# Placement of the partial-sum matmul for the layer-norm mean around the last tile of the two mixer output projections

A Trainium2 kernel in raw Bass, reviewed for correctness before it was run.

## The reference

~~~python
import math
import jax, jax.numpy as jnp
from jax import lax
import numpy as np
D_MODEL = 1024
BATCH = 1
SEQ = 256
DEPTH = 2
DEC_BATCH = 8
DEC_SEQ = 1
PAST_LEN = 2048
PAGE_SIZE = 128
N_EVEN = (DEPTH + 1) // 2
N_ODD = DEPTH // 2
MIX_WIDTH = D_MODEL
HG_HEADS = 4
HG_DK = 128
HG_DV = MIX_WIDTH // 2 // HG_HEADS
GLA_HEADS = 4
GLA_DV = MIX_WIDTH // 2 // GLA_HEADS
GLA_DK = GLA_DV // 2
GLA_RANK = 16
GLA_GATE_NORM = 16.0
ML_HEADS = 4
ML_DV = MIX_WIDTH // ML_HEADS
ML_DK = ML_DV // 2
CONV_W = 4
ML_QK = 2 * ML_HEADS * ML_DK
D_FF_DENSE = 2816
D_FF_EXPERT = 3584
N_EXPERTS = 8
TOP_K = 2
CHUNK = 64
EPS = 1e-5
ALPHA = (2.0 * DEPTH) ** 0.25
BETA = (8.0 * DEPTH) ** -0.25
EVEN_WIDTHS = (HG_HEADS * HG_DK, HG_HEADS * HG_DK, HG_HEADS * HG_DV, HG_HEADS * HG_DV,
               GLA_HEADS * GLA_DK, GLA_HEADS * GLA_DK, GLA_HEADS * GLA_DV, GLA_HEADS * GLA_DV,
               GLA_RANK)
EVEN_IN = (2 * HG_HEADS * HG_DK + 2 * HG_HEADS * HG_DV + 2 * GLA_HEADS * GLA_DK
           + 2 * GLA_HEADS * GLA_DV + GLA_RANK)
ODD_WIDTHS = (ML_QK, ML_HEADS * ML_DV, ML_HEADS * ML_DV, 2 * ML_HEADS)
ODD_IN = ML_QK + 2 * ML_HEADS * ML_DV + 2 * ML_HEADS
kernel_name = "hgrn2_gla_mlstm_moe_decoder_step"
F32 = jnp.float32
def _split(z, widths):
    out, start = [], 0
    for w in widths:
        out.append(z[..., start:start + w])
        start += w
    return out
def _layernorm(x, g, b):
    xf = x.astype(F32)
    mu = jnp.mean(xf, -1, keepdims=True)
    var = jnp.mean(jnp.square(xf - mu), -1, keepdims=True)
    return ((xf - mu) * lax.rsqrt(var + EPS) * g.astype(F32) + b.astype(F32)).astype(x.dtype)
def _rms_swish_gate(o, gate, w):
    bsz, L, H, dv = o.shape
    o = o * lax.rsqrt(jnp.mean(jnp.square(o), -1, keepdims=True) + EPS) * w.astype(F32)
    return (o * jax.nn.silu(gate.reshape(bsz, L, H, dv))).reshape(bsz, L, H * dv)
def _to_chunks(t, nc, cs):
    bsz = t.shape[0]
    return jnp.moveaxis(t.reshape(bsz, nc, cs, *t.shape[2:]), 1, 0)
def _gated_linear_attention(q, k, v, log_a, s0):
    bsz, L, H, _ = q.shape
    cs = math.gcd(L, CHUNK)
    nc = L // cs
    causal = jnp.tril(jnp.ones((cs, cs), dtype=bool))
    def step(s, inp):
        qc, kc, vc, gc = inp
        bc = jnp.cumsum(gc, axis=1)
        o_inter = jnp.einsum('bthk,bhkv->bthv', qc * jnp.exp(bc), s)
        log_d = bc[:, :, None] - bc[:, None, :]
        decay = jnp.exp(jnp.where(causal[None, :, :, None, None], log_d, -jnp.inf))
        scores = jnp.einsum('bthk,bshk,btshk->btsh', qc, kc, decay)
        o = o_inter + jnp.einsum('btsh,bshv->bthv', scores, vc)
        b_last = bc[:, -1]
        s_new = (jnp.exp(b_last)[..., None] * s
                 + jnp.einsum('bshk,bshv->bhkv', kc * jnp.exp(b_last[:, None] - bc), vc))
        return s_new, o
    xs = tuple(_to_chunks(t, nc, cs) for t in (q, k, v, log_a))
    s_fin, o = lax.scan(step, s0.astype(F32), xs)
    o = jnp.moveaxis(o, 0, 1).reshape(bsz, L, H, v.shape[-1])
    return o, s_fin.astype(s0.dtype)
def _mlstm(q, k, v, ig, lf, C0, n0, m0):
    bsz, L, H, _ = q.shape
    cs = math.gcd(L, CHUNK)
    nc = L // cs
    causal = jnp.tril(jnp.ones((cs, cs), dtype=bool))
    def step(carry, inp):
        C, n, m = carry
        qc, kc, vc, ic, fc = inp
        b = jnp.cumsum(fc, axis=1)
        log_d = b[:, :, None, :] - b[:, None, :, :] + ic[:, None, :, :]
        log_d = jnp.where(causal[None, :, :, None], log_d, -jnp.inf)
        log_prev = b + m[:, None, :]
        m_t = jnp.maximum(jnp.max(log_d, axis=2), log_prev)
        d = jnp.exp(log_d - m_t[:, :, None, :])
        w_prev = jnp.exp(log_prev - m_t)
        scores = jnp.einsum('bthk,bshk->btsh', qc, kc) * d
        num = (jnp.einsum('btsh,bshv->bthv', scores, vc)
               + w_prev[..., None] * jnp.einsum('bthk,bhkv->bthv', qc, C))
        den = jnp.sum(scores, axis=2) + w_prev * jnp.einsum('bthk,bhk->bth', qc, n)
        h = num / jnp.maximum(jnp.abs(den), jnp.exp(-m_t))[..., None]
        m_new = m_t[:, -1]
        w_c = jnp.exp(b[:, -1] + m - m_new)
        w_s = jnp.exp(b[:, -1:, :] - b + ic - m_new[:, None, :])
        C_new = w_c[..., None, None] * C + jnp.einsum('bsh,bshk,bshv->bhkv', w_s, kc, vc)
        n_new = w_c[..., None] * n + jnp.einsum('bsh,bshk->bhk', w_s, kc)
        return (C_new, n_new, m_new), h
    xs = tuple(_to_chunks(t, nc, cs) for t in (q, k, v, ig, lf))
    (C, n, m), h = lax.scan(step, (C0.astype(F32), n0.astype(F32), m0.astype(F32)), xs)
    h = jnp.moveaxis(h, 0, 1).reshape(bsz, L, H, v.shape[-1])
    return h, C.astype(C0.dtype), n.astype(n0.dtype), m.astype(m0.dtype)
def _even_mixer(x, s_hg, s_gla, w_in, lb, w_gk, b_gk, gn_hg, gn_gla, w_out):
    bsz, L, _ = x.shape
    z = (x @ w_in).astype(F32)
    hq, hf, hi, hg, gq, gk, gv, gg, gr = _split(z, EVEN_WIDTHS)
    heads = lambda t, h: t.reshape(bsz, L, h, -1)
    f = lb + (1.0 - lb) * jax.nn.sigmoid(hf)
    one_minus_f = (1.0 - lb) * jax.nn.sigmoid(-hf)
    o_hg, s_hg_new = _gated_linear_attention(
        heads(jax.nn.silu(hq), HG_HEADS), heads(one_minus_f, HG_HEADS),
        heads(hi, HG_HEADS), heads(jnp.log(f), HG_HEADS), s_hg)
    log_a = jax.nn.log_sigmoid(gr @ w_gk.astype(F32) + b_gk.astype(F32)) / GLA_GATE_NORM
    o_gla, s_gla_new = _gated_linear_attention(
        heads(gq * GLA_DK ** -0.5, GLA_HEADS), heads(gk, GLA_HEADS),
        heads(gv, GLA_HEADS), heads(log_a, GLA_HEADS), s_gla)
    y = jnp.concatenate([_rms_swish_gate(o_hg, hg, gn_hg), _rms_swish_gate(o_gla, gg, gn_gla)], axis=-1)
    return y.astype(x.dtype) @ w_out, s_hg_new, s_gla_new
def _odd_mixer(x, C0, n0, m0, conv0, w_in, b_gate, conv_w, conv_b, hn_w, w_out):
    bsz, L, _ = x.shape
    z = (x @ w_in).astype(F32)
    u, v, o_pre, gates = _split(z, ODD_WIDTHS)
    full = jnp.concatenate([conv0.astype(F32), u], axis=1)
    cw = conv_w.astype(F32)
    uc = conv_b.astype(F32)
    for j in range(CONV_W):
        uc = uc + full[:, j:j + L] * cw[j]
    q, k = _split(jax.nn.silu(uc), (ML_HEADS * ML_DK, ML_HEADS * ML_DK))
    gates = gates + b_gate.astype(F32)
    ig, fg = gates[..., :ML_HEADS], gates[..., ML_HEADS:]
    heads = lambda t: t.reshape(bsz, L, ML_HEADS, -1)
    h, C, n, m = _mlstm(heads(q * ML_DK ** -0.5), heads(k), heads(v), ig,
                        jax.nn.log_sigmoid(fg), C0, n0, m0)
    mu = jnp.mean(h, -1, keepdims=True)
    var = jnp.mean(jnp.square(h - mu), -1, keepdims=True)
    h = (h - mu) * lax.rsqrt(var + EPS) * hn_w.astype(F32).reshape(ML_HEADS, ML_DV)
    y = jax.nn.sigmoid(o_pre) * h.reshape(bsz, L, ML_HEADS * ML_DV)
    return y.astype(x.dtype) @ w_out, C, n, m, full[:, L:].astype(conv0.dtype)
def _swiglu(x, w1, w3, w2):
    return (jax.nn.silu(x @ w1) * (x @ w3)) @ w2
def _moe(x, w_router, w1, w3, w2):
    logits = (x @ w_router).astype(F32)
    top_v, top_i = lax.top_k(logits, TOP_K)
    top_w = jax.nn.softmax(top_v, axis=-1)
    gate = jnp.sum(jax.nn.one_hot(top_i, N_EXPERTS, dtype=F32) * top_w[..., None], axis=-2)
    y = jnp.zeros(x.shape, F32)
    for e in range(N_EXPERTS):
        y = y + gate[..., e:e + 1] * _swiglu(x, w1[e], w3[e], w2[e]).astype(F32)
    return y.astype(x.dtype)
def _trunk(x, s_hg, s_gla, s_C, s_n, s_m, s_conv, p):
    lb_all = jnp.cumsum(jax.nn.softmax(p['hg_lower_bounds'].astype(F32), axis=0), axis=0)
    hg_out, gla_out, C_out, n_out, m_out, conv_out = [], [], [], [], [], []
    for layer in range(DEPTH):
        i = layer // 2
        if layer % 2 == 0:
            mix, hg_new, gla_new = _even_mixer(
                x, s_hg[i], s_gla[i], p['w_in_even'][i], lb_all[i], p['w_gk'][i], p['b_gk'][i],
                p['gn_hg'][i], p['gn_gla'][i], p['w_out_even'][i])
            hg_out.append(hg_new)
            gla_out.append(gla_new)
            x = _layernorm(ALPHA * x + mix, p['ln1_g'][layer], p['ln1_b'][layer])
            ffn = _swiglu(x, p['w1_dense'][i], p['w3_dense'][i], p['w2_dense'][i])
        else:
            mix, C_new, n_new, m_new, conv_new = _odd_mixer(
                x, s_C[i], s_n[i], s_m[i], s_conv[i], p['w_in_odd'][i], p['b_gate_odd'][i],
                p['conv_w'][i], p['conv_b'][i], p['hn_w'][i], p['w_out_odd'][i])
            C_out.append(C_new)
            n_out.append(n_new)
            m_out.append(m_new)
            conv_out.append(conv_new)
            x = _layernorm(ALPHA * x + mix, p['ln1_g'][layer], p['ln1_b'][layer])
            ffn = _moe(x, p['w_router'][i], p['w1_moe'][i], p['w3_moe'][i], p['w2_moe'][i])
        x = _layernorm(ALPHA * x + ffn, p['ln2_g'][layer], p['ln2_b'][layer])
    return (x, jnp.stack(hg_out), jnp.stack(gla_out), jnp.stack(C_out), jnp.stack(n_out),
            jnp.stack(m_out), jnp.stack(conv_out))
def setup_inputs(seed: int = 0) -> dict:
    key = jax.random.key(seed)
    ks = list(jax.random.split(key, 48))
    nrm = lambda shape, scale: jax.random.normal(ks.pop(), shape, F32) * scale
    D = D_MODEL
    b_gate = jnp.concatenate([
        -1.0 + nrm((N_ODD, ML_HEADS), 0.1),
        jnp.linspace(3.0, 6.0, ML_HEADS, dtype=F32)[None] + nrm((N_ODD, ML_HEADS), 0.1)], axis=-1)
    return {
        "x_prompt": nrm((BATCH, SEQ, D), 1.0),
        "x_sample": nrm((DEC_BATCH, DEC_SEQ, D), 1.0),
        "state_hgrn": nrm((N_EVEN, DEC_BATCH, HG_HEADS, HG_DK, HG_DV), 0.5),
        "state_gla": nrm((N_EVEN, DEC_BATCH, GLA_HEADS, GLA_DK, GLA_DV), 0.5),
        "state_mlstm_C": nrm((N_ODD, DEC_BATCH, ML_HEADS, ML_DK, ML_DV), 0.3),
        "state_mlstm_n": nrm((N_ODD, DEC_BATCH, ML_HEADS, ML_DK), 0.3),
        "state_mlstm_m": nrm((N_ODD, DEC_BATCH, ML_HEADS), 1.0),
        "state_mlstm_conv": nrm((N_ODD, DEC_BATCH, CONV_W - 1, ML_QK), 1.0),
        "w_in_even": nrm((N_EVEN, D, EVEN_IN), D ** -0.5),
        "hg_lower_bounds": nrm((N_EVEN + 1, HG_HEADS * HG_DK), 0.1),
        "w_gk": nrm((N_EVEN, GLA_RANK, GLA_HEADS * GLA_DK), GLA_RANK ** -0.5),
        "b_gk": nrm((N_EVEN, GLA_HEADS * GLA_DK), 0.1),
        "gn_hg": 1.0 + nrm((N_EVEN, HG_DV), 0.01),
        "gn_gla": 1.0 + nrm((N_EVEN, GLA_DV), 0.01),
        "w_out_even": nrm((N_EVEN, MIX_WIDTH, D), MIX_WIDTH ** -0.5 * BETA),
        "w1_dense": nrm((N_EVEN, D, D_FF_DENSE), D ** -0.5),
        "w3_dense": nrm((N_EVEN, D, D_FF_DENSE), D ** -0.5),
        "w2_dense": nrm((N_EVEN, D_FF_DENSE, D), D_FF_DENSE ** -0.5 * BETA),
        "w_in_odd": nrm((N_ODD, D, ODD_IN), D ** -0.5),
        "b_gate_odd": b_gate,
        "conv_w": nrm((N_ODD, CONV_W, ML_QK), CONV_W ** -0.5),
        "conv_b": nrm((N_ODD, ML_QK), 0.01),
        "hn_w": 1.0 + nrm((N_ODD, ML_HEADS * ML_DV), 0.01),
        "w_out_odd": nrm((N_ODD, ML_HEADS * ML_DV, D), (ML_HEADS * ML_DV) ** -0.5 * BETA),
        "w_router": nrm((N_ODD, D, N_EXPERTS), D ** -0.5),
        "w1_moe": nrm((N_ODD, N_EXPERTS, D, D_FF_EXPERT), D ** -0.5),
        "w3_moe": nrm((N_ODD, N_EXPERTS, D, D_FF_EXPERT), D ** -0.5),
        "w2_moe": nrm((N_ODD, N_EXPERTS, D_FF_EXPERT, D), D_FF_EXPERT ** -0.5 * BETA),
        "ln1_g": 1.0 + nrm((DEPTH, D), 0.01),
        "ln1_b": nrm((DEPTH, D), 0.01),
        "ln2_g": 1.0 + nrm((DEPTH, D), 0.01),
        "ln2_b": nrm((DEPTH, D), 0.01),
    }
def reference(x_prompt, x_sample, state_hgrn, state_gla, state_mlstm_C, state_mlstm_n,
              state_mlstm_m, state_mlstm_conv, w_in_even, hg_lower_bounds, w_gk, b_gk,
              gn_hg, gn_gla, w_out_even, w1_dense, w3_dense, w2_dense, w_in_odd, b_gate_odd,
              conv_w, conv_b, hn_w, w_out_odd, w_router, w1_moe, w3_moe, w2_moe,
              ln1_g, ln1_b, ln2_g, ln2_b):
    params = dict(w_in_even=w_in_even, hg_lower_bounds=hg_lower_bounds, w_gk=w_gk, b_gk=b_gk,
                  gn_hg=gn_hg, gn_gla=gn_gla, w_out_even=w_out_even, w1_dense=w1_dense,
                  w3_dense=w3_dense, w2_dense=w2_dense, w_in_odd=w_in_odd, b_gate_odd=b_gate_odd,
                  conv_w=conv_w, conv_b=conv_b, hn_w=hn_w, w_out_odd=w_out_odd,
                  w_router=w_router, w1_moe=w1_moe, w3_moe=w3_moe, w2_moe=w2_moe,
                  ln1_g=ln1_g, ln1_b=ln1_b, ln2_g=ln2_g, ln2_b=ln2_b)
    z_hg = jnp.zeros((N_EVEN, BATCH, HG_HEADS, HG_DK, HG_DV), state_hgrn.dtype)
    z_gla = jnp.zeros((N_EVEN, BATCH, GLA_HEADS, GLA_DK, GLA_DV), state_gla.dtype)
    z_C = jnp.zeros((N_ODD, BATCH, ML_HEADS, ML_DK, ML_DV), state_mlstm_C.dtype)
    z_n = jnp.zeros((N_ODD, BATCH, ML_HEADS, ML_DK), state_mlstm_n.dtype)
    z_m = jnp.zeros((N_ODD, BATCH, ML_HEADS), state_mlstm_m.dtype)
    z_conv = jnp.zeros((N_ODD, BATCH, CONV_W - 1, ML_QK), state_mlstm_conv.dtype)
    y_prompt, hg_p, gla_p, C_p, n_p, m_p, conv_p = _trunk(
        x_prompt, z_hg, z_gla, z_C, z_n, z_m, z_conv, params)
    y_sample, hg_s, gla_s, C_s, n_s, m_s, conv_s = _trunk(
        x_sample, state_hgrn, state_gla, state_mlstm_C, state_mlstm_n, state_mlstm_m,
        state_mlstm_conv, params)
    return (y_prompt, y_sample, hg_p, gla_p, C_p, n_p, m_p, conv_p,
            hg_s, gla_s, C_s, n_s, m_s, conv_s)
_drawn_inputs = setup_inputs
def setup_inputs(seed=0):
    import zlib
    import numpy as np
    out = dict(_drawn_inputs(seed))
    spreads = {}
    factors = {'gn_hg': 8.0,
     'gn_gla': 8.0,
     'hn_w': 200.0,
     'ln1_g': 2.928,
     'ln2_g': 3.149,
     'conv_b': 8.0,
     'ln2_b': 2.953,
     'ln1_b': 3.188}
    for name, (base, spread) in spreads.items():
        noise = np.random.default_rng([zlib.crc32(name.encode()), seed]).standard_normal(out[name].shape)
        drawn = base * np.exp(spread * noise) if base else spread * noise
        out[name] = __import__('jax').numpy.asarray(drawn.astype(out[name].dtype))
    for name, factor in factors.items():
        out[name] = (out[name] * factor).astype(out[name].dtype)
    return out
~~~

## The kernel before

This version passed the check below.

Parts that the change does not touch are left out, as marked.

~~~python
import concourse.bass as bass
from concourse import mybir
from contextlib import ExitStack
import numpy as np
F32 = mybir.dt.float32
F32R = mybir.dt.float32r
I32 = mybir.dt.int32
U32 = mybir.dt.uint32
ALU = mybir.AluOpType
ACT = mybir.ActivationFunctionType
AX = mybir.AxisListType
P = 128
D = 1024
KD = D // P
NP_ = 256
NS = 8
N = NP_ + NS
DEPTH = 2
ALPHA = (2.0 * DEPTH) ** 0.25
EPS = 1e-5
CH = 64
NC = NP_ // CH
HG, GL = 4, 4
GPAIR = GL // 2
KT = HG + GPAIR
HV = HG + GL
GLA_DK = 64
GATE_NORM = 16.0
RANK = 16
FD = 2816 // P
MH = 4
MDV = 256
ML_SCALE = 128 ** -0.5
GLA_SCALE = GLA_DK ** -0.5
NE = 8
FE = 3584 // P
CAP = P
MAXPASS = -(-N // CAP)
TT = [(0, P), (P, P), (2 * P, NS)]
RING = 4
BLK = 512
NBLK = FE * P // BLK
GPJ = 3 * FE
NSPLIT = 4
# ... lines 45 to 53 left out
SILU_AT = {W13_AT[_b] + (11 if _b < NBLK - 1 else 10): _b for _b in range(NBLK)}
TURNED_AT = {(W13_AT[_b + 1] + 3 if _b < NBLK - 1 else W2_AT[_b - 1] + 1) + NSPLIT: _b for _b in range(NBLK)}
TURN_BANK, SLOT_BANK, FIRST_SLOT_BANK = 6, 7, 5
GATHER_BANK = [7, 2]
SCATTER_BANK = [6, 7, 3, 2, 4, 5, 6, 7]
SELECT_AT, PICK_AT = 28, 56
AHEAD = 8
ARENA = 23376
STATE = 8256
SBUF_TOP, SBUF_LOW = 229344, 4224
ARENA_AT = SBUF_TOP - 4 * ARENA
SLOT = 3072
IN0 = [*range(0, 4), *range(20, 24), *range(4, 8), 16, 17, *range(24, 28), 18, 19, *range(12, 16), *range(8, 12)]
HF, GK, HI, GV, HQ, GQ, HGATE, GGATE = (0, 16, 20, 24, 4, 18, 8, 12)
OUT0_ORDER = [4, 5, 6, 7, 0, 1, 2, 3]
PAIR_ORDER = [(0, 0), (0, 1), (0, 2), (1, 0), (1, 1), (1, 2), (0, 3), (1, 3)] + [(_i, _n) for _n in range(4, KD) for _i in range(2)]
# ... lines 70 to 73 left out
PAIRS = NS // 2
HAHEAD = 3
TOKENS_AT = 14848
VB_AT = 6400
YH_AT = HV * N + 3 * KT * N
LN_VECS = ["ln1g0", "ln1b0", "ln2g0", "ln2b0", "ln1g1", "ln1b1", "ln2g1", "ln2b1"]
LN_OF = [("ln1g0", "ln1b0"), ("ln2g0", "ln2b0"), ("ln1g1", "ln1b1"), ("ln2g1", "ln2b1")]
# ... lines 81 to 85 left out
NVEC = _at
CON, _at = {}, 0
for _n, _w in [("ident", P), ("ones", P), ("causal64", CH), ("neg", P), ("before", P), ("iota", P), ("valid", 1),
               ("eps", 1), ("one", 1)]:
    CON[_n] = (_at, _at + _w)
    _at += _w
NCON = _at
def bc(ap, shape):
    return ap.to_broadcast(list(shape))
def decoder_step(nc, A):
    ctx = ExitStack()
    with ctx:
        filled = [SBUF_LOW]
        def sb(name, shape, dt=F32):
            filled[0] += -(-int(np.prod(shape[1:])) * 4 // 32) * 32
            assert filled[0] <= ARENA_AT, (name, filled[0], ARENA_AT)
            return ctx.enter_context(nc.sbuf_tensor(name, shape, dt))
# ... lines 103 to 105 left out
        def sem(name):
            return ctx.enter_context(nc.semaphore(name))
# ... lines 108 to 121 left out
        X = sb("X", [P, KD, N])
        R = sb("R", [P, KD, N])
        SQ = sb("SQ", [P, KD, N])
# ... lines 125 to 129 left out
        bank = [ctx.enter_context(nc.psum_tensor(f"bank{b}", [P, 512], F32))[:, :] for b in range(8)]
# ... lines 131 to 134 left out
        def vec_(n, i=0, w=1):
            a = VEC[n][0] + i
            return vec[:, a:a + w]
        ident, ones = con_("ident"), con_("ones")
        eps, one = con_("eps"), con_("one")
        cur = [0]
# ... lines 141 to 156 left out
        S = region(KT * P).rearrange("p (j n) -> p j n", j=KT)
        Sp = [region(KT * P).rearrange("p (j n) -> p j n", j=KT) for _ in range(NC - 2)]
        Sp.append(SQ.rearrange("p j n -> p (j n)")[:, 1088:1088 + KT * P].rearrange("p (j n) -> p j n", j=KT))
        prob0 = maskf[:, 0:2 * HV * CH].rearrange("p (a h n) -> p a h n", a=2, h=HV)
        eml = region(KT * NC).rearrange("p (j c) -> p j c", j=KT)
# ... lines 162 to 165 left out
        gr_sb = Sp[0][0:RANK].rearrange("p j n -> p (j n)")[:, 0:N]
        b0f = SQ[:, 0:KT, :].rearrange("p j n -> p (j n)")
        b0 = SQ[:, 0:KT, :]
        o0 = R
        v0 = state[:, 6144:6144 + HV * N].rearrange("p (j n) -> p j n", j=HV)
# ... lines 171 to 173 left out
        vrows = nc.dram_tensor("vrows", (NS, D), F32).ap()
# ... lines 175 to 206 left out
        DK_AT = cur[0] - 2 * (384 + 384 + 256)
# ... lines 208 to 227 left out
        assert cur[0] <= TOKENS_AT, cur[0]
        v1 = SQ
        hsq = v1
        Cs = state[:, 0:8192].rearrange("p (h b n) -> p h b n", h=MH, b=NS)
# ... lines 232 to 237 left out
        G = region(3 * CAP).rearrange("p (t n) -> p t n", t=3)
# ... lines 239 to 241 left out
        L = region(3 * NE).rearrange("p (t e) -> p t e", t=3)
        mx = region(3 * 8).rearrange("p (t e) -> p t e", t=3)
        oh = region(3 * NE).rearrange("p (t e) -> p t e", t=3)
        oh2 = region(3 * NE).rearrange("p (t e) -> p t e", t=3)
        logitsT = SQ[0:NE, 0, :]
        sel = region(3 * NE).rearrange("p (t e) -> p t e", t=3)
        gat = region(3 * NE).rearrange("p (t e) -> p t e", t=3)
# ... lines 249 to 251 left out
        NJ = MAXPASS * NE
# ... lines 253 to 258 left out
        GT = in_arena("GT", [P, N], F32R, -(-cur[0] // 8) * 8 + 2 * D)
# ... lines 260 to 262 left out
        xrows = nc.dram_tensor("xrows", (N + 1, D), F32).ap()
# ... lines 264 to 286 left out
        part_ready, shift_ready, based, shifted = sem("part_ready"), sem("shift_ready"), sem("based"), sem("shifted")
        sqsum_ready, meansq_ready, var_ready, dsum_ready = (sem("sqsum_ready"), sem("meansq_ready"), sem("var_ready"),
                                                            sem("dsum_ready"))
        silu_ready, h_ready = sem("silu_ready"), sem("h_ready")
        hh_ready, hl_ready, w2_used = sem("hh_ready"), sem("hl_ready"), sem("w2_used")
# ... lines 292 to 331 left out
        LS = {(n, i): s for s, (n, i, _) in enumerate(loads)}
        NL = len(loads)
# ... lines 334 to 341 left out
        for s in range(28):
            jobs += [("z", IN0[s])] + behind.get(s, [])
        jobs += [("mix", 0, j) for j in range(KD)] + [("mean", 0), ("var", 0)]
        for f in range(FD):
            jobs += [("h1", f), ("h3", f)]
        jobs += [("mix", 1, j) for j in range(KD)] + [("mean", 1), ("var", 1)]
        behind1 = {3: ["gg"], 5: [("vt1", 0)], 7: ["acol", "fw", ("bc", 0), ("bc", 1)], 8: [("kt1", 0), ("sc1", 0)],
                   9: [("kt1", 1), ("sc1", 1), ("ns", 0), ("vt1", 1)], 10: [("en", 0), ("num", 0), ("den", 0)], 11: [("C", 0), ("ns", 1)],
# ... lines 350 to 355 left out
        for s in range(24):
            jobs += [("y", IN1[s])] + behind1.get(s, [])
        jobs += [("mix", 2, j) for j in range(KD)] + [("mean", 2), ("var", 2)]
        jobs += ["lgT", ("xt", 0, 0), ("xt", 0, 1), "lg"] + [("xt", t, a) for t in range(1, 3) for a in range(2)] + ["rank"]
        J = {n: i for i, n in enumerate(jobs)}
        NJOB = len(jobs)
# ... lines 362 to 374 left out
        SQ_ORDER = [[2, 3, 0, 1, 4, 5, 6, 7], [2, 3, 4, 0, 1, 5, 6, 7], [2, 3, 0, 1, 4, 5, 6, 7]]
# ... lines 376 to 379 left out
        SCALE_PARTS = [(0, 1), (1, 2), (2, 4), (4, 6), (6, 8)]
# ... lines 381 to 422 left out
        def _(sp):
# ... lines 424 to 445 left out
            for s in range(2, NL):
                load(s)
            def expert(job, row0, first=False):
                for f in range(FE):
                    if first and f < RING:
# ... lines 451 to 466 left out
        def _(pe):
# ... lines 468 to 481 left out
            def split_product(out, xh, xl, wh, wl, start, stop):
                pe.matmul(out, xh, wh, start=start, stop=False)
                pe.matmul(out, xh, wl, start=False, stop=False)
                return pe.matmul(out, xl, wh, start=False, stop=stop)
            def projection(first, last, stage):
                for g in range(first, last):
# ... lines 488 to 503 left out
            def projection_by_inputs(first, last, stage):
# ... lines 505 to 513 left out
                for c in range(KD):
                    w = slice(c * P, (c + 1) * P)
                    pe.wait_ge(xh_ready, KD * stage + c + 1)
                    for g, out in zip(range(first, last), outs):
                        pe.matmul(out, whi[:, g % NSPLIT, w], hi[:, c, :], start=(c == 0), stop=False)
                        pe.matmul(out, wlo[:, g % NSPLIT, w], hi[:, c, :], start=False, stop=False)
                    pe.wait_ge(xl_ready, KD * stage + c + 1)
                    for g, out in zip(range(first, last), outs):
                        mm = pe.matmul(out, whi[:, g % NSPLIT, w], lo[:, c, :], start=False, stop=(c == KD - 1))
                        if c == KD - 1:
                            done(mm)
# ... lines 525 to 528 left out
            for c in range(KD):
                pe.wait_ge(xl_ready, c + 1)
                w = slice(c * P, (c + 1) * P)
                pe.matmul(out, whi[:, 0, w], Xh[:, c, :], start=(c == 0), stop=False)
                pe.matmul(out, whi[:, 0, w], Xl[:, c, :], start=False, stop=False)
            pe.wait_ge(low_ready, 1)
            for c in range(KD):
                mm = pe.matmul(out, wlo[:, 0, c * P:(c + 1) * P], Xh[:, c, :], start=False, stop=(c == KD - 1))
            done(mm)
            for i in range(2):
# ... lines 539 to 595 left out
            def outputs(part, c):
# ... lines 597 to 600 left out
                for j in range(j0, j1):
                    h0, h1_ = heads_of(j)
                    if c:
                        pe.matmul(out[:, (h0 - first) * CH:(h1_ - first) * CH], Sp[c - 1][:, j, :],
                                  q0[:, h0:h1_, c * CH:(c + 1) * CH], start=True, stop=False)
                    for h in range(h0, h1_):
                        mm = pe.matmul(out[:, (h - first) * CH:(h - first + 1) * CH], vtok0[lo:lo + CH, h, a, :],
# ... lines 608 to 631 left out
                done(mm)
            def square_sum(h):
                pe.wait_ge(osq_ready, h + 1)
                done(pe.matmul(job(("ss", h))[:, 0:N], ones, SQ[:, h, :], start=True, stop=True))
            projection(4, 7, 0)
            turned_values(0)
            projection(7, 9, 0)
            turned_values(1)
            projection(9, 10, 0)
            pe.wait_ge(kp_ready, HG)
            turned_keys(0)
            turned_keys(1)
            projection(10, 11, 0)
            for m in range(2):
                wait_taken(pe, ("kt", m))
                wait_taken(pe, ("vt", m))
            updates_h(0)
            projection(11, 12, 0)
            updates_h(1)
            projection(12, 13, 0)
            updates_h(2)
            projection(13, 14, 0)
            updates_h(3)
            pe.wait_ge(qp_ready, HG)
            scores("sch", 0)
            projection(14, 15, 0)
            scores("sch", 1)
            done(pe.matmul(job("qkh")[:, 0:HG * NS], ones, prod[:, 0:HG, :].rearrange("p h b -> p (h b)"), start=True, stop=True))
            pe.wait_ge(state0_loaded, 16)
            sample_products_h(0)
            projection(15, 16, 0)
            wait_taken(pe, ("sch", 0))
            outputs("oh", 0)
            sample_products_h(1)
            projection(16, 17, 0)
            wait_taken(pe, ("u0", 0))
            outputs("oh", 1)
            pe.wait_ge(kp_ready, HG + 1)
            turned_keys(2)
            wait_taken(pe, ("osh", 0))
            turned_products(("tsh", 0), osh[:, 0:512])
            projection(17, 18, 0)
            wait_taken(pe, ("sch", 1))
            pe.wait_ge(sph_ready, 1)
            outputs("oh", 2)
            turned_values(2)
            wait_taken(pe, ("osh", 1))
            turned_products(("tsh", 1), osh[:, 512:1024])
            projection(18, 19, 0)
            pe.wait_ge(sph_ready, 2)
            outputs("oh", 3)
            turned_values(3)
            sample_values(0)
            projection(19, 20, 0)
            wait_taken(pe, ("kt", 2))
            for m in range(2, 4):
                wait_taken(pe, ("vt", m))
            updates_g(0)
            updates_g(1)
            sample_values(1)
            projection(20, 21, 0)
            updates_g(2)
            updates_g(3)
            pe.wait_ge(qp_ready, KT)
            pe.wait_ge(q_zeroed, GL)
            scores("scg", 0)
            projection(21, 22, 0)
            scores("scg", 1)
            done(pe.matmul(job("qkg")[:, 0:GL * NS], ones, prod[:, HG:HV, :].rearrange("p h b -> p (h b)"), start=True, stop=True))
            sample_products_g()
            wait_taken(pe, ("scg", 0))
            outputs("og", 0)
            projection(22, 23, 0)
            wait_taken(pe, ("u1", 0))
            outputs("og", 1)
            wait_taken(pe, ("scg", 1))
            pe.wait_ge(spg_ready, 1)
            outputs("og", 2)
            wait_taken(pe, "osg")
            turned_products("tsg", osg)
            projection(23, 24, 0)
            pe.wait_ge(spg_ready, 2)
            outputs("og", 3)
            for h in range(HG):
                square_sum(h)
            projection(24, 25, 0)
            for h in range(HG, HV):
                square_sum(h)
            projection(25, TOUT0, 0)
            def shift_sum(n):
                pe.wait_ge(part_ready, 2)
                wait_taken(pe, ("mix", n, 1))
                for k in range(2):
                    pe.wait_ge(r_ready, KD * n + k + 1)
                    mm = pe.matmul(shift_bank(n)[:, 0:N], part[:], R[:, k, :], start=(k == 0), stop=(k == 1))
                mm.then_inc(shift_ready, 1)
            def centred_sum(n, k):
                pe.wait_ge(r_ready, KD * n + k + 1)
                return pe.matmul(bank[J[("mean", n)] % 8][:, 0:N], ones, R[:, k, :], start=(n == 1 and k == 2),
                                 stop=(k == KD - 1))
            def square_sum_of(n, k, start=False, stop=False):
                pe.wait_ge(sq_ready, squares_at(n, k))
                return pe.matmul(bank[J[("var", n)] % 8][:, 0:N], ones, SQ[:, k, :], start=start, stop=stop)
            def open_sums(n):
                job(("mean", n))
            def open_square_sums(n):
                pe.wait_ge(based, 3 * (n + 1))
                pe.wait_ge(shifted, n + 1)
                job(("var", n))
            def two_projections(first, stage):
                hi, lo = Xin[stage]
                outs = [job(tiles[first + i][2])[:, 0:N] for i in range(2)]
                spin(outs[0], 6, Xh[:, 0, 0:P], Xh[:, 1, :])
                pe.wait_ge(low_ready, first + 1)
                for i, n in PAIR_ORDER:
                    g, c = first + i, OUT0_ORDER[n]
                    if i == 0:
                        pe.wait_ge(xl_ready, KD * stage + n + 1)
                    elif n == 0:
                        spin(outs[1], 5, Xh[:, 0, 0:P], Xh[:, 1, :])
                        pe.wait_ge(low_ready, g + 1)
                    w = slice(c * P, (c + 1) * P)
                    mm = split_product(outs[i], whi[:, g % NSPLIT, w], wlo[:, g % NSPLIT, w], hi[:, c, :], lo[:, c, :],
                                       n == 0, n == KD - 1)
                    if n == KD - 1:
                        done(mm)
            def out_projection(first, stage, n):
                if n == 2:
                    pe.wait_ge(low_ready, first + 1)
                    out = bank[J[("mix", 2, 0)] % 8][:, 0:N]
                    pe.wait_ge(bank_free[J[("mix", 2, 0)] % 8], J[("mix", 2, 0)] // 8)
                    spin_on_tile(out, 8, first)
                    pe.wait_ge(hstd_ready, MH)
                    spin_on_tile(out, 3, first)
                if stage == 1:
                    two_projections(first, stage)
                    projection(first + 2, first + 3, stage)
                else:
                    projection(first, first + 3, stage)
                shift_sum(n)
                projection(first + 3, first + KD - 1, stage)
                g = first + KD - 1
                out = job(tiles[g][2])[:, 0:N]
                open_sums(n)
                pe.wait_ge(low_ready, g + 1)
                hi, lo = Xin[stage]
                for i, c in enumerate(OUT0_ORDER if stage == 1 else range(KD)):
                    w = slice(c * P, (c + 1) * P)
                    mm = split_product(out, whi[:, g % NSPLIT, w], wlo[:, g % NSPLIT, w], hi[:, c, :], lo[:, c, :],
                                       i == 0, i == KD - 1)
                    if i == 5:
                        pe.wait_ge(dsum_ready, n // 2 + 1)
                        pe.matmul(bank[J[("mean", n)] % 8][:, 0:N], ones, SQ[:, 7, :], start=True, stop=False)
                done(mm)
                open_square_sums(n)
                pe.wait_ge(sqsum_ready, n + 1)
                pe.matmul(bank[J[("var", n)] % 8][:, 0:N], ones, SQ[:, 0, :], start=True, stop=False)
                done(centred_sum(n, 7))
                done(square_sum_of(n, 7, stop=True))
            def layernorm():
                for k in range(KD):
                    pe.wait_ge(r_ready, KD * 3 + k + 1)
                    mm = pe.matmul(bank[0][:, 0:N], ones, R[:, k, :], start=(k == 0), stop=(k == KD - 1))
                mm.then_inc(psum_ready, 1)
                for k in range(KD):
                    pe.wait_ge(sq_ready, KD * 3 + k + 1)
                    mm = pe.matmul(bank[1][:, 0:N], ones, SQ[:, k, :], start=(k == 0), stop=(k == KD - 1))
                mm.then_inc(psum_ready, 1)
            out_projection(TOUT0, 1, 0)
            projection_by_inputs(T13, T13 + 3, 2)
            projection(T13 + 3, T2, 2)
            outs = []
            for f in range(FD - 2):
                g = T2 + f
                pe.wait_ge(low_ready, g + 1)
                pe.wait_ge(hl_ready, f + 1)
                for j in range(KD):
                    if f == 0:
                        outs.append(job(("mix", 1, j))[:, 0:N])
                    w = slice(j * P, (j + 1) * P)
                    mm = split_product(outs[j], whi[:, g % NSPLIT, w], wlo[:, g % NSPLIT, w], *hidden_parts(f),
                                       f == 0, False)
                mm.then_inc(w2_used, 1)
            pe.wait_ge(low_ready, T2 + FD)
            pe.wait_ge(hl_ready, FD)
            for j in range(KD):
                w = slice(j * P, (j + 1) * P)
                for f in range(FD - 2, FD):
                    g = T2 + f
                    mm = split_product(outs[j], whi[:, g % NSPLIT, w], wlo[:, g % NSPLIT, w], *hidden_parts(f),
                                       False, f == FD - 1)
                done(mm)
                if j == 2:
                    shift_sum(1)
                if j == 6:
                    open_sums(1)
                    centred_sum(1, 2)
                    centred_sum(1, 3)
            centred_sum(1, 4)
            centred_sum(1, 5)
            centred_sum(1, 6)
            done(centred_sum(1, 7))
            open_square_sums(1)
            square_sum_of(1, 6, start=True)
            square_sum_of(1, 7)
            pe.wait_ge(sqsum_ready, 2)
            for k in range(2):
                mm = pe.matmul(bank[J[("var", 1)] % 8][:, 0:N], ones, SQ[:, k, :], start=False, stop=(k == 1))
            done(mm)
            def gate_logits():
                pe.wait_ge(x_ready, 2 * KD)
                out = job("gg")
                for c in range(KD):
                    for i in range(2):
                        mm = pe.matmul(out[32 * i:32 * i + MH, 0:N], wgate[:, c, i * MH:(i + 1) * MH], X[:, c, :],
                                       start=(c == 0), stop=(c == KD - 1))
                done(mm)
            def value_turns(h):
                for i in range(2):
                    wait_taken(pe, ("y", V1 + 2 * h + i))
                out = job(("vt1", h))
                for i in range(4):
                    mm = pe.transpose(out[:, i * P:(i + 1) * P], v1[:, 2 * h + i // 2, (i % 2) * P:(i % 2 + 1) * P], ident)
                done(mm)
            picks = [bc(ident[0:MH, h:h + 1], [MH, P]) for h in range(MH)]
            def row_columns():
                pe.wait_ge(rows_ready, 1)
                out = job("acol")
                for s in range(2):
                    mm = pe.transpose(out[:, s * MH:(s + 1) * MH], rows[:, 0, s * P:(s + 1) * P], ident[0:MH, 0:MH])
                done(mm)
                pe.wait_ge(exprow_ready, 1)
                out = job("fw")
                for h in range(MH):
                    mm = pe.matmul(out[:, h * 3 * NS:(h + 1) * 3 * NS], picks[h], bcrow[:, NP_:NP_ + 3 * NS], start=True, stop=True)
                done(mm)
            def spread_row(part, h):
                row = bcrow[:, 0:NP_] if part == "bc" else enrow
                done(pe.matmul(job((part, h))[:, 0:NP_], picks[h], row, start=True, stop=True))
            def key_scores(h):
                pe.wait_ge(qk_ready, max(QK1.index(h), QK1.index(MH + h)) + 1)
                q, k = qk[:, h, :], qk[:, MH + h, :]
                out = job(("kt1", h))
                for s in range(2):
                    mm = pe.transpose(out[:, s * P:(s + 1) * P], k[:, s * P:(s + 1) * P], ident)
                done(mm)
                out = job(("sc1", h))
                pe.matmul(out[:, 0:NP_], k[:, 0:P], q[:, 0:NP_], start=True, stop=True)
                done(pe.matmul(out[:, NP_:NP_ + P], k[:, P:NP_], q[:, P:NP_], start=True, stop=True))
            def weighted_values(h):
                spread_row("en", h)
                pe.wait_ge(p1_ready, h + 1)
                wait_taken(pe, ("vt1", h))
                pr = Pr[:, h % 2, :]
                out = job(("num", h))
                for v in range(2):
                    c0 = h * MDV + v * P
                    pe.matmul(out[:, v * NP_:(v + 1) * NP_], vtok[:, 0, c0:c0 + P], pr[:, 0:NP_], start=True, stop=False)
                    mm = pe.matmul(out[:, v * NP_ + P:(v + 1) * NP_], vtok[:, 1, c0:c0 + P], pr[:, NP_:NP_ + P],
                                   start=False, stop=True)
                done(mm)
                out = job(("den", h))
                pe.matmul(out[:, 0:NP_], ones, pr[:, 0:NP_], start=True, stop=False)
                done(pe.matmul(out[:, P:NP_], ones, pr[:, NP_:NP_ + P], start=False, stop=True))
            def final_state(h):
                pe.wait_ge(kw_ready, h + 1)
                out = job(("C", h))
                for s in range(2):
                    pe.matmul(out[:, 0:MDV], kw[:, h % 2, s, :], vtok[:, s, h * MDV:(h + 1) * MDV],
                              start=(s == 0), stop=(s == 1))
                for s in range(2):
                    mm = pe.matmul(out[:, MDV:MDV + 1], kw[:, h % 2, s, :], one, start=(s == 0), stop=(s == 1))
                done(mm)
            def state_products(p):
                out = job(("ns", p))
                for h in range(MH):
                    mm = pe.matmul(out[32 * h:32 * h + 32, :], qk[:, h, N - 32:N], Cs[:, h, 2 * p:2 * p + 2, :], start=True, stop=True)
                done(mm)
            def turned_state_products(p):
                wait_taken(pe, ("ns", p))
                turned_products(("tns", p), nsb[:, p % 2, :])
            def sample_value_rows(m):
                out = job(("vs1", m))
                for i in range(4):
                    mm = pe.transpose(out[0:NS, i * P:(i + 1) * P], v1[:, 4 * m + i, NP_:N], ident)
                done(mm)
            def head_mean(h):
                pe.wait_ge(h1_ready, h + 1)
                done(product(job(("hm", h))[:, 0:NP_], lambda c: ones, lambda c: h1[:, 2 * h + c, 0:NP_], 2))
            def head_square(h):
                pe.wait_ge(hsq_ready, h + 1)
                done(product(job(("hv", h))[:, 0:NP_], lambda c: ones, lambda c: hsq[:, 2 * h + c, 0:NP_], 2))
            T = TIN1
            def sample_sum():
                pe.wait_ge(qn_ready, 1)
                done(pe.matmul(job("qn")[:, 0:2 * MH * NS], ones, qns, start=True, stop=True))
            def sample_mean(name, src):
                done(product(job(name)[:, 0:MH * NS], lambda c: ones, lambda c: src[:, c:KD:2, :], 2))
            projection_by_inputs(T, T + 3, 3)
            projection(T + 3, T + 4, 3)
            gate_logits()
            projection(T + 4, T + 6, 3)
            value_turns(0)
            projection(T + 6, T + 8, 3)
            row_columns()
# ... lines 937 to 1028 left out
            for t in range(3):
                for s in range(t + 1):
                    mm = pe.matmul(out[:, t * NE:(t + 1) * NE], con_("before") if s == t else ones, sel[:, s, :],
                                   start=(s == 0), stop=(s == t))
            done(product(out[:, 3 * NE:4 * NE], lambda c: ones, lambda c: sel[:, c, :], 3))
            def wait_bank(b):
                pe.wait_ge(bank_free[b], len(range(b, NJOB, 8)))
# ... lines 1036 to 1095 left out
            def scatter(j, last):
                for k in range(KD):
# ... lines 1098 to 1105 left out
                    out, y = bank[SCATTER_BANK[k]][:, 0:N], slice(k * P, (k + 1) * P)
                    pe.matmul(out, yh[:, y], GT[:], start=True, stop=False)
                    mm = pe.matmul(out, yl[:, y], GT[:], start=False, stop=True)
                    mm.then_inc(sc_psum, 1)
            def begin(j):
                pe.wait_ge(xgl_ready, j * 2 + 3)
                hidden(j, 0, 0, 1)
            def expert(j, last=False):
                hidden(j, 0, 1)
                for b in range(1, NBLK):
# ... lines 1116 to 1147 left out
        def _(act):
            own = Own(act, act_own)
            A_ = nc.scalar.activation
# ... lines 1151 to 1212 left out
            def root_mean_squares(h0, h1_):
                for h in range(h0, h1_):
                    take(("ss", h), SQ[:, h, :], ACT.Ln, scale=1.0 / P, bias=eps).then_inc(freed(("ss", h)), 1)
                for h in range(h0, h1_):
                    wait_taken(act, ("ss", h))
                A_(SQ[:, h0:h1_, :], SQ[:, h0:h1_, :], ACT.Exp, scale=-0.5).then_inc(rms_ready, 1)
            nc.scalar.preload_act_table_set("natural_log_exp_and_others")
            act.wait_ge(lbc_ready, 1)
# ... lines 1221 to 1286 left out
            for h in range(HG):
                A_(SQ[:, h, :], o0[:, h, :], ACT.Square).then_inc(osq_ready, 1)
            round_tile(23 + NSPLIT)
            take_gate(23)
# ... lines 1291 to 1294 left out
            for h in range(HG, HV):
                A_(SQ[:, h, :], o0[:, h, :], ACT.Square).then_inc(osq_ready, 1)
            nc.scalar.preload_act_table_set("natural_log_exp_and_others")
            round_tile(24 + NSPLIT)
# ... lines 1299 to 1310 left out
            def square(n, k):
                if k < 2:
                    act.wait_ge(shifted, n + 1)
                else:
                    act.wait_ge(r_ready, KD * n + k + 1)
                A_(SQ[:, k, :], R[:, k, :], ACT.Square).then_inc(sq_ready, 1)
            def deviation(n):
                see(act, ("mean", n))
                act.wait_ge(sqsum_ready, n + 1)
                A_(SQ[:, 2, :], bank[J[("mean", n)] % 8][:, 0:N], ACT.Square, scale=1.0 / D).then_inc(meansq_ready, 1)
                act.wait_ge(var_ready, n + 1)
                own.settle(A_(nm[:], nm[:], ACT.Ln, bias=eps))
# ... lines 1323 to 1570 left out
            layernorm(2)
            def round_granule(j, g, first=False):
                s = NL + g // 3
                if g % 3 == 0:
# ... lines 1575 to 1596 left out
            def take_gathered(j):
                for a in range(2):
                    act.wait_ge(xg_psum, j * 2 + (a + 1))
                    A_(xgh[:, 4 * a:4 * a + 4, :].rearrange("p k n -> p (k n)"), bank[GATHER_BANK[a]], ACT.Copy)\
                        .then_inc(xgh_ready, 1)
            def expert(j, last=False):
                nc.scalar.preload_act_table_set("silu_and_others")
                for g in range(AHEAD, GPJ):
# ... lines 1605 to 1632 left out
            for k in range(KD):
                if k % 2 == 0:
                    act.wait_ge(centred, k // 2 + 1)
                A_(SQ[:, k, :], R[:, k, :], ACT.Square).then_inc(sq_ready, 1)
            nc.scalar.preload_act_table_set("natural_log_exp_and_others")
            act.wait_ge(psum_ready, NJOB + 2)
# ... lines 1639 to 1644 left out
        def _(dve):
            own = Own(dve, dve_own)
            V = nc.vector
# ... lines 1648 to 1803 left out
            def normed(h):
                w = vec_("gn_hg") if h < HG else vec_("gn_gla")
                dve.wait_ge(rms_ready, h // HG + 1)
                V.scalar_tensor_tensor(out=o0[:, h, :], in0=o0[:, h, :], scalar=w, in1=SQ[:, h, :],
                                       op0=ALU.mult, op1=ALU.mult).then_inc(on_ready, 1)
            def gated_output(h):
# ... lines 1810 to 1859 left out
            def first_squares(n):
                dve.wait_ge(sq_ready, max(squares_at(n, k) for k in range(4)))
                own.settle(V.tensor_tensor(SQ[:, 0:2, :], SQ[:, 0:2, :], SQ[:, 2:4, :], ALU.add))
            def more_squares(n):
                dve.wait_ge(sq_ready, squares_at(n, 5))
                return V.tensor_tensor(SQ[:, 0:2, :], SQ[:, 0:2, :], SQ[:, 4:6, :], ALU.add)
            def last_squares(n):
                own.settle(V.tensor_tensor(SQ[:, 0, :], SQ[:, 0, :], SQ[:, 1, :], ALU.add))
                dve.wait_ge(sq_ready, squares_at(n, 6))
                V.tensor_tensor(SQ[:, 0, :], SQ[:, 0, :], SQ[:, 6, :], ALU.add).then_inc(sqsum_ready, 1)
            def sum_to_fifth(n):
                dve.wait_ge(r_ready, KD * n + 6)
                own.settle(V.tensor_tensor(SQ[:, 6:8, :], R[:, 2:4, :], R[:, 4:6, :], ALU.add))
                own.settle(V.tensor_tensor(SQ[:, 7, :], SQ[:, 6, :], SQ[:, 7, :], ALU.add))
            def sum_to_sixth(n):
                dve.wait_ge(r_ready, KD * n + 7)
                V.tensor_tensor(SQ[:, 7, :], SQ[:, 7, :], R[:, 6, :], ALU.add).then_inc(dsum_ready, 1)
            def less_mean(n, k):
                return V.tensor_tensor(R[:, k:k + 2, :], R[:, k:k + 2, :], bc(SQ[:, 3, :].unsqueeze(1), [P, 2, N]), ALU.subtract)
            def scale(n, part):
                a, b = SCALE_PARTS[part]
# ... lines 1881 to 1885 left out
            def layernorm(n, g=None):
                see(dve, ("var", n))
                dve.wait_ge(meansq_ready, n + 1)
                V.scalar_tensor_tensor(out=nm[:], in0=bank[J[("var", n)] % 8][:, 0:N], scalar=1.0 / D, in1=SQ[:, 2, :],
                                       op0=ALU.mult, op1=ALU.subtract).then_inc(var_ready, 1)
                own.settle(V.tensor_scalar(SQ[:, 3, :], see(dve, ("mean", n))[:, 0:N], 1.0 / D, None, ALU.mult))
                dve.nop().then_inc(freed(("mean", n)), 1)
                dve.wait_ge(sq_ready, KD * (n + 1))
                own.start(less_mean(n, 0))
# ... lines 1895 to 2092 left out
            def centre_samples():
                mean = see(dve, "hms")[:, 0:MH * NS].rearrange("p (h b) -> p h b", h=MH)
                for v in range(2):
                    own.start(V.scalar_tensor_tensor(out=hs[:, :, v, :], in0=mean, scalar=-1.0 / MDV, in1=hs[:, :, v, :],
                                                     op0=ALU.mult, op1=ALU.add))
                own.wait()
# ... lines 2099 to 2328 left out
            def rest_of_y(j, a):
                dve.wait_ge(yh_ready, j * 2 + (a + 1))
                cols = slice(a * BLK, (a + 1) * BLK)
                V.tensor_tensor(yl[:, cols], bank[4 + a], yh[:, cols].bitcast(F32), ALU.subtract).then_inc(yl_ready, 1)
            def expert(j, last=False):
                slots(j)
                for g in range(AHEAD, GPJ):
# ... lines 2336 to 2454 left out
_OUT = {
# ... lines 2456 to 2464 left out
def _constants():
    p = np.arange(P)[:, None]
    f = np.arange(P)[None, :]
    parts = {
        "ident": (p == f), "ones": np.ones((P, P)), "causal64": (p % CH <= f[:, :CH]),
        "neg": np.where(p > f, -1e30, 0.0), "before": (p < f), "iota": np.broadcast_to(f, (P, P)),
        "valid": (p < NS), "eps": np.full((P, 1), EPS), "one": np.ones((P, 1)),
    }
    con = np.concatenate([np.asarray(parts[n], np.float32) for n in CON], 1)
    mask = np.ones((KT, N), np.float32)
    mask[:, 0:NP_:CH] = 0
    mask[:, NP_:] = 0
# ... lines 2477 to 2521 left out
def kernel(**inputs):
    import concourse.bacc as _bacc
    from concourse.bass_utils import run_bass_kernel_spmd as _run
    arrays = _layout(inputs)
    nc = _bacc.Bacc("TRN2", target_bir_lowering=False, num_devices=1, dynamic_dma_scratch_size=4096)
    A = {n: nc.dram_tensor(f"in_{n}", t.shape, mybir.dt.from_np(t.dtype), kind="ExternalInput").ap()
         for n, t in arrays.items()}
    for n, shape in _OUT.items():
        A[n] = nc.dram_tensor(n, shape, F32, kind="ExternalOutput").ap()
# ... lines 2531 to 2551 left out
~~~

## The change

The last output tile of each mixer projection now runs its eight split products back to back, with no wait in the middle of the accumulation. Once the tile is handed over, the tensor engine waits for the vector engine's running sum of the residual tiles and opens the mean's accumulation with it. The variance sum and the last residual tile then follow as before, so the arithmetic is unchanged and the last tile no longer depends on when the vector engine delivers its sum.

~~~diff
--- before.py
+++ after.py
@@ -778,12 +778,11 @@
                 for i, c in enumerate(OUT0_ORDER if stage == 1 else range(KD)):
                     w = slice(c * P, (c + 1) * P)
                     mm = split_product(out, whi[:, g % NSPLIT, w], wlo[:, g % NSPLIT, w], hi[:, c, :], lo[:, c, :],
                                        i == 0, i == KD - 1)
-                    if i == 5:
-                        pe.wait_ge(dsum_ready, n // 2 + 1)
-                        pe.matmul(bank[J[("mean", n)] % 8][:, 0:N], ones, SQ[:, 7, :], start=True, stop=False)
                 done(mm)
+                pe.wait_ge(dsum_ready, n // 2 + 1)
+                pe.matmul(bank[J[("mean", n)] % 8][:, 0:N], ones, SQ[:, 7, :], start=True, stop=False)
                 open_square_sums(n)
                 pe.wait_ge(sqsum_ready, n + 1)
                 pe.matmul(bank[J[("var", n)] % 8][:, 0:N], ones, SQ[:, 0, :], start=True, stop=False)
                 done(centred_sum(n, 7))
~~~

## The check

The check is the build for the chip, then a run in the instruction-level simulator with its race detector on. The run must end, and the outputs must be finite and agree with the reference within bounds. The ways it can end:

A. it passes
B. a data race: two accesses to the same memory (SBUF, PSUM or DRAM) that nothing orders, a PSUM bank conflict among them
C. a semaphore race: a wait that different increments can meet, or an increment or clear that is not ordered with a wait and can change what the wait sees
D. deadlock or hang: instructions wait on each other for ever, whether the build finds the cycle, the simulator stops, or the run times out
E. NaN or inf turns up in an output or on the way
F. wrong values: finite, but they differ from the reference by more than the check allows
G. a read of memory that was never written or still holds another tile's data, or an access out of bounds
H. the build refuses the kernel: no space, an operand or instruction that the hardware rules do not allow, or a check of the builder such as low-precision accumulation
I. the chip stops the program with an error

## The review, before the run

The change touches `out_projection`, used for n = 0 and n = 2. The dense layer norm (n = 1) has its own code and does not use `dsum_ready`.

**SQ[:, 7, :], the doubtful place.** This slice has two lives within one layer norm.
- First life: the vector engine writes the running sum there. `sum_to_fifth` writes `SQ[:, 6:8, :]`, and `sum_to_sixth` ends with `.then_inc(dsum_ready, 1)`. The tensor engine then reads it as the moving operand of the mean matmul.
- Second life: the scalar engine overwrites it in `square(n, 7)` with `A_(SQ[:, k, :], R[:, k, :], ACT.Square)`. `square_sum_of(n, 7, stop=True)` reads that value.

The read-after-write of the first life is ordered by `pe.wait_ge(dsum_ready, n // 2 + 1)`, before and after the change. The write-after-read between the two lives is what matters.

`square(n, 7)` waits only for `act.wait_ge(r_ready, KD * n + k + 1)`, which is 8 for n = 0 and 24 for n = 2. That count is reached when R[:, 7] exists, and R[:, 7] is built from the product ("mix", n, 7) that `done(mm)` announces.

Before the change, the matmul that reads SQ[:, 7] was issued at i == 5, ahead of the last split product. Matmuls complete in program order (the Trainium skill, "TensorE: Matmul & The Clock Gate"). The increment on that last product therefore also proved that the read was over. The chain was: read of SQ[:, 7], `done(mm)`, R[:, 7], `r_ready`, square.

After the change, `done(mm)` comes first. An increment attached to a matmul covers that matmul and the matmuls that preceded it, not the matmul that follows. The vector engine can take the tile, form R[:, 7] and raise `r_ready`, and the scalar engine may write SQ[:, 7] while the mean matmul is still waiting or streaming.

Other edges that might close this:
- `dsum_ready` runs from vector to tensor engine, the wrong direction.
- `based`, `shifted` and `sqsum_ready` are waits of the tensor engine here, and all come after the read.
- The next tensor-engine increment after the read is `done(centred_sum(n, 7))`. The visible code of `square` does not wait for it. `deviation` sees ("mean", n), but the square order ends in 7 and would naturally be issued before `deviation`.

In time the matmul would usually win, since a PSUM take and an add lie between. Nothing enforces that, and a detector that follows semaphores will report a tensor-engine read against a scalar-engine write. If the order did flip, the mean would include R[:, 7] squared in place of the sum of R[:, 2..6].

**Semaphore counts.** `dsum_ready` rises once for n = 0 and once for n = 2. The waits are 0 // 2 + 1 = 1 and 2 // 2 + 1 = 2. Unchanged and safe.

**Deadlock.** `sum_to_sixth` needs `r_ready` of KD * n + 7, that is tiles 0 to 6. It already completed without the last tile in the earlier version. Waiting later only relaxes it.

**PSUM banks.** ("mix", n, 7), ("mean", n) and ("var", n) are consecutive jobs, hence different banks. `open_sums(n)` still claims the mean bank before the write. `start=True` clears one bank's bits (the Trainium skill, "PSUM — Partial Sum Buffer"), so it cannot disturb the mix or variance sums.

**Mean accumulation.** The dsum matmul still comes first with `start=True`. `centred_sum(n, 7)` has start False for n = 0 and 2, and stop at k = 7. Safe.

**SQ[:, 0] and SQ[:, 6].** Their users keep their waits (`sqsum_ready`, `sq_ready`). The move does not touch them.

**Shapes and dtypes.** The same operands and slices are used as in the version that passed. No new allocation and no new read of unwritten memory.

**Least trust:** the relocated `pe.matmul(... ones, SQ[:, 7, :], start=True, stop=False)` below `done(mm)`, against `square(n, 7)`.

Chances: A 8%, B 86%, C 1%, D 2%, E 0.5%, F 1.5%, G 0.5%, H 0.3%, I 0.2%.

Forecast: B

## The result

The version failed with a data race.

~~~text
RaceCondition: Single-core race (core 0)
WRITE(SQ) without proper synchronization with prior op READ(SQ) which is PE instruction #1088, but this WRITE is only synchronized with PE instructions through #1087.
Prior Instruction I-2295 :  PE Matmult wait:S[dsum_ready]>=1 out=[dt.float32@bank4_set:[[512, 128], [1, 264]]] in=[dt.float32@SQ_set+1848:[[2112, 128], [1, 264]], dt.float32@con_set+128:[[707, 128], [1, 128]]] start_tensor_calc=True stop_tensor_calc=False tile_size=(128, 128) tile_position=(0, 0) 
Current Instruction I-7771 : ACT Activation wait:S[r_ready]>=8 out=[dt.float32@SQ_set+1848:[[2112, 128], [1, 264]]] in=[dt.float32@R_set+1848:[[2112, 128], [1, 264]], 0, 1, 0] func=ActivationFunctionType.Square  update:S[sq_ready]++1
~~~

## The repair

A later version passed the same check. Against the failing version:

~~~diff
--- before.py
+++ after.py
@@ -773,21 +773,22 @@
                 g = first + KD - 1
                 out = job(tiles[g][2])[:, 0:N]
                 open_sums(n)
                 pe.wait_ge(low_ready, g + 1)
                 hi, lo = Xin[stage]
                 for i, c in enumerate(OUT0_ORDER if stage == 1 else range(KD)):
                     w = slice(c * P, (c + 1) * P)
                     mm = split_product(out, whi[:, g % NSPLIT, w], wlo[:, g % NSPLIT, w], hi[:, c, :], lo[:, c, :],
                                        i == 0, i == KD - 1)
+                    if i == KD - 2:
+                        pe.wait_ge(dsum_ready, n // 2 + 1)
+                        pe.matmul(bank[J[("mean", n)] % 8][:, 0:N], ones, SQ[:, 7, :], start=True, stop=False)
                 done(mm)
-                pe.wait_ge(dsum_ready, n // 2 + 1)
-                pe.matmul(bank[J[("mean", n)] % 8][:, 0:N], ones, SQ[:, 7, :], start=True, stop=False)
                 open_square_sums(n)
                 pe.wait_ge(sqsum_ready, n + 1)
                 pe.matmul(bank[J[("var", n)] % 8][:, 0:N], ones, SQ[:, 0, :], start=True, stop=False)
                 done(centred_sum(n, 7))
                 done(square_sum_of(n, 7, stop=True))
             def layernorm():
                 for k in range(KD):
                     pe.wait_ge(r_ready, KD * 3 + k + 1)
                     mm = pe.matmul(bank[0][:, 0:N], ones, R[:, k, :], start=(k == 0), stop=(k == KD - 1))
~~~

## Why

The fault is in `out_projection`. In the failing version these lines stand in this order:

`done(mm)`
`pe.wait_ge(dsum_ready, n // 2 + 1)`
`pe.matmul(bank[J[("mean", n)] % 8][:, 0:N], ones, SQ[:, 7, :], start=True, stop=False)`

SQ[:, 7] holds two different things within one layer norm. First the vector engine keeps its running sum there, and the mean matmul reads it. Later the scalar engine writes the square of the last residual tile over it, in `square(n, 7)`.

The scalar engine's only visible wait for that write is `act.wait_ge(r_ready, KD * n + k + 1)`. For n = 0 and k = 7 that is 0 + 7 + 1 = 8. No wait shown in `square` says directly that the mean matmul has finished reading.

In the version before the change, the order came through a chain. The read stood inside the loop at `if i == 5:`, ahead of the last split products. `done(mm)` attached the increment to the final matmul of the last tile. Matmuls complete in program order, so that increment also covered the read. R[:, 7] is built from that tile, `r_ready` follows from R[:, 7], and the square follows from `r_ready`.

Moving the read below `done(mm)` takes it out of the chain. The increment now covers the last product but not the matmul after it. From there `r_ready` can reach 8 and the square can start before the mean matmul has finished reading.

The tool's message fits in each particular:
- The read is a PE Matmult with `wait:S[dsum_ready]>=1`. The wait value n // 2 + 1 equals 1 only for n = 0 among the two uses, 0 and 2.
- Its operand is `SQ_set+1848`. One tile is N = 264 elements, and 7 × 264 = 1848, so this is tile 7.
- The write is a Square from `R_set+1848` to `SQ_set+1848` with `wait:S[r_ready]>=8`, which is `square(0, 7)`.
- The write is ordered after PE instructions through #1087, and the read is #1088. The gap is exactly one instruction, which agrees with #1087 being the matmul that carries the increment of `done(mm)`. The message does not name #1087.

The repair adds, inside the loop, `if i == KD - 2:` with the wait and the matmul, and removes the same two lines below `done(mm)`. KD − 2 is 6, so the read is issued after the seventh of eight split products. The three matmuls of the eighth follow it, and the last of these carries the increment. The increment covers the read again, so the chain to `square(n, 7)` is restored.

Both halves of the diff are one move. This is a cure and not a silencing, because the write now really follows the read. Trip 6 passes here as trip 5 did in the version before the change, so neither of these trips is special. For this chain to hold, the read has to come before the matmul that announces the last tile.

The new place adds no deadlock, as the passing run shows. The code agrees: `sum_to_sixth` waits for `KD * n + 7`, that is, residual tiles 0 to 6, and does not need the tile in progress. The mean and the last mix tile use different banks, so the interleaved `start=True` does not touch the open product.

A separate semaphore from the mean matmul to the scalar engine would also order the two (not run).

The run stopped at n = 0. The n = 2 use goes through the same lines and should carry the same fault, but no run shows it. How R[:, 7] is formed and where `square` is called stand in lines left out. Their part of the chain is inferred from the names, the waits and the passing versions.

## On a chip

It could do harm: the engines run in parallel with only semaphores between them (the Trainium skill, "Trainium Architecture — The Big Picture"), and none orders this write after this read. If the scalar engine wrote first, the mean would take in the square of R[:, 7] in place of the running sum, giving wrong values without an error. How often timing would allow it is not shown.

## The review in hindsight

The review was right. The step that decided it was asking what had protected SQ[:, 7] before the change: "The increment on that last product therefore also proved that the read was over." From this it followed that a read placed after `done(mm)` had lost its cover. The forecast pair, the mean matmul's read against the write of `square(n, 7)` behind `r_ready` of 8, is the pair the tool named.

It also looked for another edge and found none in the printed code: `dsum_ready` runs the wrong way, and `done(centred_sum(n, 7))` is not waited for by the visible code of `square`.

One remark is weaker than the rest: "In time the matmul would usually win, since a PSUM take and an add lie between." No run or timing shown supports it. The forecast did not depend on it.

## What to carry to other kernels

When an instruction is moved past one that increments a semaphore, list the buffers it reads and find who writes them next. The increment may have ordered that write without anything in the source saying so. A semaphore update on a matmul covers that matmul and the matmuls before it, and none after it, so a matmul read that relies on it must not be issued later. Give special care to scratch slices with two lives, such as a running sum later overwritten by a square.
